# A change to a kernel

A Trainium2 kernel in Tile. Each change is traced through the code before it is run; then its result is given, and at the end why.

## The inputs

From the reference program:

~~~python
D_MODEL = 1024
BATCH = 1
SEQ = 2048
DEPTH = 1
HEAD_DIM = 64
MIX_WIDTH = D_MODEL
FOX_HEADS = (MIX_WIDTH // 2) // HEAD_DIM
SWA_Q_HEADS = (MIX_WIDTH // 2) // HEAD_DIM
SWA_KV_HEADS = 2
SWA_GROUP = SWA_Q_HEADS // SWA_KV_HEADS
WINDOW = 128
Q_BLOCK = 128
ROPE_THETA = 10000.0
RMS_EPS = 1e-6
FOX_W = FOX_HEADS * HEAD_DIM
SWA_W = SWA_Q_HEADS * HEAD_DIM
SWA_KV_W = SWA_KV_HEADS * HEAD_DIM
IN_SIZES = (FOX_W, FOX_W, FOX_W, FOX_HEADS, FOX_W, SWA_W, SWA_KV_W, SWA_KV_W, SWA_W)
IN_WIDTH = FOX_W * 4 + FOX_HEADS + SWA_W * 2 + SWA_KV_W * 2
kernel_name = "hybrid_fox_swa_sink_parallel_heads"
_drawn_inputs = setup_inputs
def setup_inputs(seed: int = 0) -> dict:
    key = jax.random.key(seed)
    ks = jax.random.split(key, 12)
    x = jax.random.normal(ks[0], (BATCH, SEQ, D_MODEL), jnp.float32)
    c = jax.random.normal(ks[1], (BATCH, D_MODEL), jnp.float32)
    positions = jnp.broadcast_to(jnp.arange(SEQ, dtype=jnp.int32)[None, :], (BATCH, SEQ))
    w_ada = jax.random.normal(ks[2], (DEPTH, D_MODEL, 3 * D_MODEL), jnp.float32) * (0.5 * D_MODEL ** -0.5)
    b_ada = jax.random.normal(ks[3], (DEPTH, 3 * D_MODEL), jnp.float32) * 0.02
    g_pre = 1.0 + 0.1 * jax.random.normal(ks[4], (DEPTH, D_MODEL), jnp.float32)
    w_in = jax.random.normal(ks[5], (DEPTH, D_MODEL, IN_WIDTH), jnp.float32) * D_MODEL ** -0.5
    b_fgate = jax.random.uniform(ks[6], (DEPTH, FOX_HEADS), jnp.float32, 1.0, 4.0)
    sinks = jax.random.normal(ks[7], (DEPTH, SWA_Q_HEADS), jnp.float32)
    w_out = jax.random.normal(ks[8], (DEPTH, MIX_WIDTH, D_MODEL), jnp.float32) * MIX_WIDTH ** -0.5
    g_post = 1.0 + 0.1 * jax.random.normal(ks[9], (DEPTH, D_MODEL), jnp.float32)
    return {"x": x, "c": c, "positions": positions, "w_ada": w_ada, "b_ada": b_ada,
            "g_pre": g_pre, "w_in": w_in, "b_fgate": b_fgate, "sinks": sinks,
            "w_out": w_out, "g_post": g_post}
def setup_inputs(seed=0):
    import zlib
    import numpy as np
    out = dict(_drawn_inputs(seed))
    spreads = {}
    factors = {'sinks': 8.0}
    for name, (base, spread) in spreads.items():
        noise = np.random.default_rng([zlib.crc32(name.encode()), seed]).standard_normal(out[name].shape)
        drawn = base * np.exp(spread * noise) if base else spread * noise
        out[name] = __import__('jax').numpy.asarray(drawn.astype(out[name].dtype))
    for name, factor in factors.items():
        out[name] = (out[name] * factor).astype(out[name].dtype)
    return out
~~~

## The kernel

This version passes the check below. Parts that the changes do not touch are left out, as marked.

~~~python
import math
from contextlib import ExitStack
import concourse.bass as bass
import concourse.tile as tile
from concourse import mybir
from concourse.bass_isa import ReduceOp
from concourse.masks import make_identity
from concourse._compat import with_exitstack
F32 = mybir.dt.float32
F16 = mybir.dt.float16
BF16 = mybir.dt.bfloat16
I32 = mybir.dt.int32
# ... lines 13 to 15 left out
P = 128
S = 2048
D = 1024
KT = D // P
NB = S // P
CH = 512
NCH = S // CH
HALF = 1024
EPS = 1e-6
PS_SCALE = 2.0 ** -25
NEG = -1.0e30
VB = P + 8
# ... lines 28 to 30 left out
XM, XR, VW = 66, 69, 129
# ... lines 32 to 52 left out
):
    nc = tc.nc
    V, A, G, PE, SP = nc.vector, nc.scalar, nc.gpsimd, nc.tensor, nc.sync
# ... lines 56 to 59 left out
    dram = ctx.enter_context(tc.tile_pool(name="dram", bufs=1, space=DRAM))
    bkx = ExitStack()
    ps_bk = bkx.enter_context(tc.tile_pool(name="ps_bk", bufs=1, space=PSUM, reuse_waits="tile"))
    psx = ExitStack()
    ps_x = psx.enter_context(tc.tile_pool(name="ps_x", bufs=5, space=PSUM, reuse_waits="tile"))
    const = ctx.enter_context(tc.tile_pool(name="const", bufs=1))
    small = ctx.enter_context(tc.tile_pool(name="small", bufs=4))
    o_d = [dram.tile([CH, D], F32, name="o_d0")] + [dram.tile([4, 2, P, D], F16, name=f"o_d{t}") for t in range(1, NCH)]
# ... lines 68 to 71 left out
    def pow2_floor(dst, src, bits_tag):
        t = sm(1, bits_tag)
        V.tensor_scalar(t[:], src, 1.0e-30, None, op0=ALU.max)
        V.tensor_scalar(dst.bitcast(I32), t[:].bitcast(I32), 0x7F800000, None, op0=ALU.bitwise_and)
    def rsqrt_mean(dst, ss, n):
        for _ in rsqrt_parts(dst, ss, n):
            pass
    def rsqrt_parts(dst, ss, n, more=None):
# ... lines 80 to 89 left out
        for it in range(3):
# ... lines 91 to 97 left out
            y2 = dst if it == 2 else sm(n, "rs_y")
            V.scalar_tensor_tensor(y2[:], t[:], 1.5, y[:], op0=ALU.add, op1=ALU.mult)
            y = y2
    def root_scale(dst, ss):
        h = small.tile([P, 1], I32, tag="rs_h", name="sc_h")
        V.tensor_scalar(h[:], ss.bitcast(I32), 1, None, op0=ALU.logical_shift_right)
        V.tensor_scalar(dst.bitcast(I32), h[:], -1, 0x5F3759DF + (15 << 23), op0=ALU.mult, op1=ALU.add)
    right = ExitStack()
    hpx = ExitStack()
    hlate = ctx.enter_context(tc.tile_pool(name="hlate", bufs=1))
    hpool = hpx.enter_context(tc.tile_pool(name="hpool", bufs=1))
    wpool = right.enter_context(tc.tile_pool(name="wpool", bufs=2, side="right"))
    wpq = right.enter_context(tc.tile_pool(name="wpq", bufs=1, side="right"))
    mxp = right.enter_context(tc.tile_pool(name="mxp", bufs=3, side="right"))
    early = ExitStack()
    def early_pool(name, bufs):
        return early.enter_context(tc.tile_pool(name=name, bufs=bufs, side="right", reuse_waits="tile"))
# ... lines 115 to 117 left out
    swc = swx.enter_context(tc.tile_pool(name="swc", bufs=1))
    hT = [(hpool if i < 2 else hlate).tile([P, 2, KT, CH], F16, name=f"hT{i}") for i in range(NCH)]
# ... lines 120 to 126 left out
    identh = const.tile([P, P], F16, name="identh")
# ... lines 128 to 149 left out
    bk = [ps_bk.tile([P, CH], F32, name=f"bk{n}") for n in range(3)]
    held, order_ = set(), [0, 1, 2]
    def bank(hold=False):
        n = next(n for n in order_ if n not in held)
        order_.remove(n)
        order_.append(n)
        if hold:
            held.add(n)
        return n
    def release(n):
        held.discard(n)
        order_.remove(n)
        order_.append(n)
# ... lines 163 to 170 left out
    wq = {}
    kaps_seen = []
    first = ("kb", "vb", "zb0")
    def w_load(key, pieces, eng=None):
        width = VB if key == "vb" else P
        raw = (vbw if key == "vb" else wpool).tile([P, KT, width], F32, tag="wraw", name=f"wr_{key}")
# ... lines 177 to 180 left out
        wq[key] = [raw]
    def w_max(key):
        mx = sm(1, "w_mx")
        V.tensor_reduce(mx[:], wq[key][0][:], axis=AX.XY, op=ALU.max, apply_absolute_value=True)
# ... lines 185 to 187 left out
        wq[key].append(md)
    def w_back(key):
        mxr = mxp.tile([P, P], F32, tag="mxr", name="mxr")
        G.dma_start(mxr[:], wq[key].pop().rearrange("p o -> (p o)").partition_broadcast(P))
        wq[key].append(mxr)
    def w_scale(key):
        floor = key[:2] == "qk"
        raw, mxr = wq[key]
        if key in first:
            mx2 = mxr
        else:
            mx2 = sm(1, "w_mx2")
            V.tensor_reduce(mx2[:], mxr[:], axis=AX.X, op=ALU.max)
        pw = sm(1, "w_pw")
        pow2_floor(pw[:], mx2[:], "w_p2")
        if floor:
            V.tensor_tensor(pw[:], pw[:], pfl[:], op=ALU.max)
        sw = sm(1, "w_sw")
        V.reciprocal(sw[:], pw[:])
        V.tensor_scalar(sw[:], sw[:], 2.0 ** 14, None, op0=ALU.mult)
        wq[key] = [raw, pw, sw]
    def w_high(key):
# ... lines 210 to 216 stand in the diff
        raw, pw, sw, whl = wq[key]
        ks = slice(KT * part // parts, KT * (part + 1) // parts)
        V.scalar_tensor_tensor(whl[:, 1, ks], raw[:, ks], sw[:], whl[:, 0, ks], op0=ALU.mult, op1=ALU.subtract)
        if part == parts - 1:
            wq[key] = whl
            pws[key] = pw
    def w_split(key):
        w_scale(key)
        w_high(key)
        w_low(key, 0, 1)
    def o_store(on, pool, ci, rows_, cols_, eng, lag):
        if ci == 0:
            eng.dma_start(o_d[0][rows_, cols_].rearrange("(u p) c -> p u c", p=P), on)
            return
        u0, u1 = rows_.start // P, rows_.stop // P
        oh = pool.tile([P, u1 - u0, 2, on.shape[-1]], F16, tag="oh", name="oh")
        def low():
            V.tensor_tensor(oh[:, :, 1], on, oh[:, :, 0], op=ALU.subtract)
            eng.dma_start(o_d[ci][u0:u1, :, :, cols_].rearrange("u n p c -> p (u n) c"),
# ... lines 236 to 241 stand in the diff
        return const.tile([P, 1], F32, name=name)
    def w_done(key):
        kind, j = key[:2], key[2:]
        pw = pws[key]
        if kind == "qk":
            kap = kappa(pw, key)
            scl[key] = col(f"scl_{key}")
            V.tensor_scalar(scl[key][:], kap[:], kap[:], 0.125, op0=ALU.mult, op1=ALU.mult)
            isc[key] = col(f"isc_{key}")
            V.reciprocal(isc[key][:], scl[key][:])
        elif kind == "qb":
            kap = kappa(pw, key)
            scl[key] = col(f"scl_{key}")
            V.tensor_scalar(scl[key][:], kap[:], kaps["kb"][:], 0.125, op0=ALU.mult, op1=ALU.mult)
        elif kind == "va":
            kaps[key] = kappa(pw, key)
        else:
            czs[key] = col(f"cz_{key}")
            V.tensor_scalar(czs[key][:], pw[:], pH[:], 2.0 ** -29, op0=ALU.mult, op1=ALU.mult)
            n = int(j) + (4 if kind == "zb" else 0)
            V.tensor_tensor(fac8[:, n:n + 1], kaps["vb" if kind == "zb" else f"va{j}"][:], czs[key][:], op=ALU.mult)
    def pieces(key):
        kind, j = key[:2], int(key[2:] or 0)
        if kind == "vb":
            return [(OFF_VB, P), (OFF_FA, 8)]
        if kind == "qk":
            return [(OFF_QA + j * 64, 64), (OFF_KA + j * 64, 64)]
        return [({"qb": OFF_QB, "kb": OFF_KB, "va": OFF_VA, "za": OFF_ZA, "zb": OFF_ZB}[kind] + j * P, P)]
    def proj_units(key, ci, evac):
        st_ = {}
        def unit(k):
            if k == 0:
                st_[0] = bank(True)
            whl, ps = wq[key], bk[st_[0]][:]
            for n, (a, b) in enumerate(((0, 0), (0, 1), (1, 0))):
                PE.matmul(ps, whl[:, a, k, :], hT[ci][:, b, k, :],
                          start=(k == 0 and n == 0), stop=(k == KT - 1 and n == 2))
# ... lines 279 to 306 stand in the diff
            def mul():
                V.scalar_tensor_tensor(t[:], t[:], 1.0, ps, op0=ALU.add, op1=ALU.mult)
                free()
                G.dma_start(z_d[kt, :, ci * CH:(ci + 1) * CH], t[:])
            after(1, lambda: A.activation(t[:], ps, AF.Tanh, scale=czs[key][:]))
            after(2, mul)
        return evac
    xt, rstd, xlate = {}, {}, {}
    def load_x(t):
        if t // 4 == 1:
            xt[t] = hT[3][:, (t % 4) // 2, 4 * (t % 2):4 * (t % 2) + 4, :].rearrange("p k n -> p (k n)").bitcast(F32)
        else:
            xt[t] = (xlate["pool"] if t >= 12 else xin).tile([P, D], F32, tag="xt", name=f"xt{t}")[:]
        SP.dma_start(xt[t], xs[t * P:(t + 1) * P, :])
    def squares(ci, us=range(4)):
        if ci not in rstd:
            rstd[ci] = sm(4, "ss"), sm(4, "rst")
        for u in us:
            junk = hst.tile([P, D], BF16, tag="junk", name="junk", bufs=1)
            A.activation(junk[:], xt[ci * 4 + u], AF.Square, accum_out=rstd[ci][0][:, u:u + 1])
    def root(ci):
        ss, rst = rstd[ci]
        rsqrt_mean(rst, ss[:], 4)
    def normal(ci, us=range(4)):
        for u in us:
# ... lines 332 to 336 left out
    def turn(ci, k):
        px = ps_x.tile([P, CH], F32, tag="x", name="px")
        for u in range(4):
            PE.transpose(px[:, u * P:(u + 1) * P], xt[ci * 4 + u][:, k * P:(k + 1) * P], ident[:])
        hf = hst.tile([P, CH], F32, tag="hf", name="hf")
        hi, lo = hT[ci][:, 0, k, :], hT[ci][:, 1, k, :]
        def scaled():
            for dst in ([hi] if k % 2 == 0 else []) + [hf[:]]:
                A.activation(dst, px[:], AF.Identity, scale=Gp[:, k:k + 1], bias=Shp[:, k:k + 1])
        def split():
            if k % 2:
                V.tensor_copy(hi, hf[:])
            V.tensor_tensor(lo, hf[:], hi, op=ALU.subtract)
# ... lines 350 to 354 left out
    def spread(g):
        gr, gc = slice(32 * g, 32 * g + 32), slice(g * CH, (g + 1) * CH)
        for r in range(4):
            rr = slice(32 * r, 32 * r + 32)
# ... lines 359 to 361 left out
    st = start.enter_context(tc.tile_pool(name="start", bufs=1, reuse_waits="tile"))
    wad = start.enter_context(tc.tile_pool(name="wad", bufs=8, reuse_waits="tile"))
    with tc.manual_schedule():
# ... lines 365 to 383 left out
        for key in first[:2]:
# ... lines 385 to 389 left out
        PE.transpose(bk[0][:, :P], rows[:], ident[:])
        cols = st.tile([P, 40], F32, name="cols")
        V.tensor_copy(cols[:], bk[0][:, :40])
# ... lines 393 to 399 left out
        pm = {1: [ps_x.tile([P, CH], F32, tag="x", name="pm") for _ in range(2)], 0: [bk[1], bk[2]]}
        acc = [st.tile([P, D], F32, name=f"acc{n}") for n in range(2)]
        def ada_mm(half, lhsT, rows_, begin, end):
            for n in range(2):
                PE.matmul(pm[half][n][:], lhsT, rows_[:, n * CH:(n + 1) * CH], start=begin, stop=end)
# ... lines 405 to 414 left out
        def ada_col(half, dst):
            for n in range(2):
# ... lines 417 to 419 left out
                V.tensor_reduce(dst[:, 4 * n:4 * n + 4], dg, axis=AX.X, op=ALU.add)
# ... lines 421 to 480 left out
        for n, key in enumerate(first[:2]):
            V.tensor_reduce(mx3[:, n:n + 1], wq[key][0][:], axis=AX.XY, op=ALU.max, apply_absolute_value=True)
        PE.transpose(bk[0][0:2, 0:P], mx3[:], ident[:])
# ... lines 484 to 487 left out
        V.tensor_reduce(m3[:], bk[0][0:2, 0:P], axis=AX.X, op=ALU.max)
        dg3 = st.tile([2, 2], F32, name="dg3")
        V.tensor_scalar(dg3[:], ident[0:2, 0:2], m3[:], None, op0=ALU.mult)
        PE.matmul(bk[0][:, P:P + 2], ones[0:2, :], dg3[:], start=True, stop=True)
# ... lines 492 to 496 left out
        V.tensor_copy(mxs[:, 0:2], bk[0][:, P:P + 2])
        for n, key in enumerate(first[:2]):
            wq[key].append(mxs[:, n:n + 1])
        w_scale("kb")
        w_scale("vb")
        w_high("kb")
        w_high("vb")
# ... lines 504 to 515 left out
        w_low("kb", 0, 1)
        w_low("vb", 0, 1)
# ... lines 518 to 529 left out
        PE.transpose(bk[0][0:1, 0:P], bmx[:], ident[:])
        bm = st.tile([1, 1], F32, name="bm")
        V.tensor_reduce(bm[:], bk[0][0:1, 0:P], axis=AX.X, op=ALU.max)
        PE.matmul(bk[0][:, P:P + 1], ones[0:1, :], bm[:], start=True, stop=True)
        pow2_floor(pH[:], bk[0][:, P:P + 1], "p2t")
# ... lines 535 to 539 left out
        root1 = rsqrt_parts(rstd[1][1], rstd[1][0][:], 4)
        for k in range(KT):
            turned[k][0]()
            turned[k][1]()
            if k >= 2:
                next(root1, None)
            if k + 5 < KT:
                turned.append(turn(0, k + 5))
        V.tensor_reduce(mxs[:, 2:3], wq["zb0"][0][:], axis=AX.XY, op=ALU.max, apply_absolute_value=True)
        for key in ("kb", "vb"):
            kaps[key] = kappa(pws[key], key)
        V.tensor_scalar(kf[:], kaps["vb"][:], PS_SCALE, None, op0=ALU.mult)
        normal(1, (0, 1))
        spread(0)
        for t in range(8, 12):
            load_x(t)
    start.close()
    fx, abp = {}, None
    def open_fox():
        nonlocal abp
        xlx.close()
        abp = swa_pool("abp", 4)
# ... lines 562 to 567 stand in the diff
        fx["crow"] = fxv.tile([P, P], F16, name="crow")
        for ap, val in ((vt[:, :, :, 64:65], 1.0), (cst[:], 0.0), (fx["lk"][:], 0.0), (fx["lq"][0][:], 0.0),
                        (fx["lq"][1][:], 0.0), (cst[:, 64:65], XA), (cst[:, 65:66], XB),
                        (cst[:, 66:67], XA), (cst[:, 67:68], XB), (cst[:, 68:69], XC)):
            V.memset(ap, val)
    def const_turn():
# ... lines 574 to 583 stand in the diff
    op_ = swa_pool("op", 3)
    onp = swa_pool("onp", 2)
    stp = swa_pool("stp", 2)
    kvp = swa_pool("kvp", 1)
    swt = swa_pool("swt", 1)
    fap = swa_pool("fap", 1)
    xlx = ExitStack()
    xlate["pool"] = xlx.enter_context(tc.tile_pool(name="xlate", bufs=4, reuse_waits="tile"))
    fl = fap.tile([P, NB, 8], F32, name="fl")
    kst = [kvp.tile([P, 2, S], F16, name=f"kst{g}") for g in range(2)]
    vb = kvp.tile([P, NB, 2, P], F16, name="vb")
    def evac_rope(ci, finish, pool):
        cols_ = slice(ci * CH, (ci + 1) * CH)
        def evac(ps, free):
            qf = swt.tile([P, CH], F32, tag="qf", name="qf")
            qs = swt.tile([P, CH], F32, tag="qs", name="qs")
            qc = op_.tile([P, CH], F32, tag="tz", name="qc")
            stg = (pool or abp).tile([P, 2, CH], F16, tag="st", name="stb")
            def copy():
                A.activation(qf[:], ps, AF.Copy, scale=PS_SCALE)
                for r in range(4):
                    SP.dma_start(qs[32 * r:32 * r + 32, :], qf[32 * (r ^ 1):32 * (r ^ 1) + 32, :])
            def cos():
                V.scalar_tensor_tensor(qc[:], ps, PS_SCALE, cosT[:, cols_], op0=ALU.mult, op1=ALU.mult)
# ... lines 608 to 620 left out
    def kb_units(ci):
        cols_ = slice(ci * CH, (ci + 1) * CH)
# ... lines 623 to 626 left out
        return proj_units("kb", ci, evac_rope(ci, finish, stp))
    def vb_units(ci):
        st_ = {}
        def unit(n_):
            u = n_ // 2
            if n_ % 4 == 0:
                st_[u // 2] = bank(True)
            whl, o = wq["vb"], (u % 2) * VB
            ps = bk[st_[u // 2]][:, o:o + VB]
            for k in range(4 * (n_ % 2), 4 * (n_ % 2) + 4):
                for n, (a, b) in enumerate(((0, 0), (1, 0), (0, 1))):
                    PE.matmul(ps, hT[ci][:, a, k, u * P:(u + 1) * P], whl[:, b, k, :],
                              start=(k == 0 and n == 0), stop=(k == KT - 1 and n == 2))
            if n_ % 4 == 3:
                t0, n = 4 * ci + 2 * (u // 2), st_[u // 2]
                ps2 = bk[n][:, 0:2 * VB].rearrange("p (t c) -> p t c", t=2)
                def high():
                    for h in range(2):
                        A.activation(vb[:, t0:t0 + 2, h, 0:64], ps2[:, :, 64 * h:64 * h + 64], AF.Copy, scale=PS_SCALE)
                def low():
                    for h in range(2):
                        V.scalar_tensor_tensor(vb[:, t0:t0 + 2, h, 64:128], ps2[:, :, 64 * h:64 * h + 64], PS_SCALE,
                                               vb[:, t0:t0 + 2, h, 0:64], op0=ALU.mult, op1=ALU.subtract)
                    V.scalar_tensor_tensor(fl[:, t0:t0 + 2, :], ps2[:, :, P:VB], kf[:],
                                           bfg[:].unsqueeze(1).broadcast_to([P, 2, 8]), op0=ALU.mult, op1=ALU.add)
                    release(n)
                after(1, high)
                after(2, low)
        return [lambda n=n: unit(n) for n in range(8)]
    def gates():
# ... lines 657 to 665 left out
        def sums():
            lsf = nf[:].rearrange("p t h -> p (t h)")
            held_ = bank(True)
            pc = bk[held_][:]
            PE.matmul(pc[:, 0:P], triu[:], lsf, start=True, stop=True)
            PE.matmul(pc[:, P:2 * P], ones[:], lsf, start=True, stop=True)
# ... lines 672 to 674 left out
            release(held_)
# ... lines 676 to 693 left out
        fx["sums"] = sums()
    ab = {}
    def qb_units(j, ci):
        def finish(stg):
            ab[j, ci] = stg
        return proj_units(f"qb{j}", ci, evac_rope(ci, finish, None))
    class Pair:
        def __init__(self, j, i):
            self.j, self.i, self.g = j, i, j // 2
            self.blocks = [(i + e, max(i + e - 1, 0), 1 + min(i + e, 1)) for e in range(2)]
            self.at = [0, 2 * self.blocks[0][2]]
            self.nt = 2 * sum(b[2] for b in self.blocks)
        def scores(self):
            self.pss = ps_s.tile([P, 2, CH], F32, tag="s", name="pss")
            q = ab[self.j, self.i // 4]
            for e, (i, k0, nk) in enumerate(self.blocks):
                qo, o = (i % 4) * P, e * 2 * P
                for n, (a, b) in enumerate(((0, 0), (0, 1), (1, 0))):
                    for h in range(2):
                        r = slice(64 * h, 64 * h + 64)
                        PE.matmul(self.pss[:, h, o:o + nk * P], q[r, a, qo:qo + P],
# ... lines 715 to 729 left out
        def exps(self):
            self.rs = sm(4, "b_rs")
            for e, (i, k0, nk) in enumerate(self.blocks):
                for h in range(2):
                    p, c = self.sm_[:, e, h, :nk * P + 1], slice(2 * e + h, 2 * e + h + 1)
                    A.activation(p, p, AF.Exp, bias=self.nb[:, c], accum_out=self.rs[:, c])
        def turn(self):
            nt = self.nt
            px = ps_t.tile([P, 8, P], F32, tag="t", name="pxb")
            for e, (i, k0, nk) in enumerate(self.blocks):
                for h in range(2):
                    for b in range(nk):
                        PE.transpose(px[:, self.at[e] + h * nk + b, :], self.sm_[:, e, h, b * P:(b + 1) * P], ident[:])
            self.ptt = ptp.tile([P, 2, 8, P], F16, tag="pt", name="ptb")
            hi, lo = self.ptt[:, 0, 0:nt, :], self.ptt[:, 1, 0:nt, :]
            def low():
                V.tensor_tensor(lo, px[:, 0:nt, :], hi, op=ALU.subtract)
                self.rinv = sm(4, "b_ri")
                V.reciprocal(self.rinv[:], self.rs[:])
            after(1, lambda: A.activation(hi, px[:, 0:nt, :], AF.Copy))
            after(2, low)
        def pv(self):
            j, i = self.j, self.i
            po = ps_pv.tile([P, 4, 64], F32, tag="pv", name="pob")
            for e, (i_, k0, nk) in enumerate(self.blocks):
                for h in range(2):
                    for b in range(nk):
                        for n, (pp_, vv) in enumerate(((0, 0), (0, 1), (1, 0))):
                            PE.matmul(po[:, 2 * e + h, :], self.ptt[:, pp_, self.at[e] + h * nk + b, :],
                                      vb[:, k0 + b, self.g, 64 * vv:64 * vv + 64],
                                      start=(b == 0 and n == 0), stop=(b == nk - 1 and n == 2))
            def out_():
                on = onp.tile([P, 2, P], F32, tag="on", name="on")
                V.tensor_tensor(on[:].rearrange("p e (h d) -> p (e h) d", h=2), po[:],
                                self.rinv[:].unsqueeze(2).broadcast_to([P, 4, 64]), op=ALU.mult)
                o_store(on[:], onp, i // 4, slice((i % 4) * P, (i % 4 + 2) * P), slice((4 + j) * P, (5 + j) * P), G, 1)
# ... lines 766 to 772 stand in the diff
                                           (9, lambda: w_high(key)), (7, lambda: w_low(key, 0)),
# ... lines 774 to 779 stand in the diff
                    if n >= 3:
                        events.setdefault((13, 13, 14, 15, 16)[n - 3], []).append(f)
                else:
                    events.setdefault(max(at - lead, n), []).append(f)
        if key not in pkeys:
            pkeys.append(key)
# ... lines 786 to 795 stand in the diff
        PE.transpose(bk[2][0:1, 0:P], mxs[:, 2:3], ident[:])
        V.tensor_reduce(mz[:], bk[2][0:1, 0:P], axis=AX.X, op=ALU.max)
    def z_all():
        PE.matmul(bk[2][:, P:P + 1], ones[0:1, :], mz[:], start=True, stop=True)
        V.tensor_copy(mxs[:, 2:3], bk[2][:, P:P + 1])
        wq["zb0"].append(mxs[:, 2:3])
    at_slice(10, z_row)
    at_slice(12, z_all)
    for u in (2, 3):
        at_slice(11 + u, lambda u=u: normal(1, (u,)))
    at_slice(1, lambda: [load_x(t) for t in range(12, 16)])
    for ci in range(NCH):
        n0 = len(punits)
        add("kb", kb_units(ci))
        add("vb", vb_units(ci))
        if ci < 3:
            add(*others[ci])
            mine, punits[n0:] = punits[n0:], []
            at_ = ([14, 16, 17, 18, 19, 20, 21, 22], [6, 8, 10, 12, 14, 16, 18, 20], [6, 7, 9, 10, 12, 13, 15, 16])[ci]
            for n, u in enumerate(mine):
                punits.append(u)
# ... lines 817 to 820 left out
                    at_slice(n0 + (3 if ci else 9) + u, lambda ci=ci, u=u: squares(ci + 2, (u,)))
                    at_slice(len(punits) - (0 if ci else 10) + u, lambda ci=ci, u=u: normal(ci + 2, (u,)))
                at_slice(len(punits) - 13, lambda ci=ci: root(ci + 2))
            at_slice(n0 + 12, lambda ci=ci: spread(ci + 1))
    n0 = len(punits)
    at_slice(n0, lambda: open_fox())
    at_slice(n0 + 8, gates)
    add("qb0", qb_units(0, 0))
    add(*others[3])
    add("qb0", qb_units(0, 1))
    add(*others[4])
    N_PRO = len(punits)
    for n in range(4):
        at_slice(N_PRO + 20 + 3 * n, lambda: next(fx["sums"], None))
    qbs = [(f"qb{c_ // 4}", qb_units(c_ // 4, c_ % 4)) for c_ in range(2, 16)]
    n_o = 5
    for n, (key, us) in enumerate(qbs):
        add(key, us)
        lim = 5 + 5 * (n + 1) // 4 if n + 1 < len(qbs) else len(others)
        for key2, us2 in others[n_o:lim]:
            add(key2, us2)
# ... lines 842 to 849 stand in the diff
            T = Ts[hd % 2]
            stg = stp.tile([P, 2, CH], F16, tag="st", name="stq")
            def lo():
                V.scalar_tensor_tensor(stg[:, 1, :], ps, PS_SCALE, stg[:, 0, :], op0=ALU.mult, op1=ALU.subtract)
                free()
                SP.dma_start(T[0:64, 0:2, cols_], stg[0:64, 0, :].unsqueeze(1).broadcast_to([64, 2, CH]))
                SP.dma_start(T[64:128, 3, cols_], stg[64:128, 0, :])
                SP.dma_start(T[0:64, 2:4, cols_], stg[64:128, :, :])
                SP.dma_start(T[64:128, 1, cols_], stg[0:64, 1, :])
            after(1, lambda: A.activation(stg[:, 0, :], ps, AF.Copy, scale=PS_SCALE))
            after(2, lo)
        return evac
    def qk_units(hd, ci):
        return proj_units(f"qk{hd}", ci, evac_qk(hd, ci))
    def za_units(hd, n):
        j, ci = hd // 2, 2 * (hd % 2) + n
        return proj_units(f"za{j}", ci, evac_z(j, f"za{j}", ci))
# ... lines 867 to 874 stand in the diff
            if part in (3, 5):
                add(f"za{(hd - 1) // 2}", za_units(hd - 1, (part - 3) // 2))
            else:
                add(f"qk{hd}", qk_units(hd, (0, 1, 2, 0, 3)[part]))
    add("qk7", qk_units(7, 0))
    add("za3", za_units(6, 0))
    add("qk7", qk_units(7, 1))
    add("qk7", qk_units(7, 2))
    add("za3", za_units(6, 1))
    N_OPEN = len(punits)
    add("qk7", qk_units(7, 3))
    N_LAST = len(punits)
    for n in range(2):
        add("za3", za_units(7, n))
    windows = [Pair(j, i) for j in range(4) for i in range(0, NB, 2)]
    pos = [0]
    def fill(n, each=None):
        for _ in range(n):
            for f in events.pop(pos[0], []):
                f()
            punits[pos[0]]()
# ... lines 896 to 965 left out
    def fox_pool(name, bufs, **kw):
        return fox.enter_context(tc.tile_pool(name=name, bufs=bufs, reuse_waits="tile", **kw))
# ... lines 968 to 970 left out
    bk += [ps_bx.tile([P, CH], F32, name=f"bk{n}") for n in (3, 4)]
    order_ += [3, 4]
    foxl, foxo = ExitStack(), ExitStack()
    op_ = foxl.enter_context(tc.tile_pool(name="opa", bufs=2, reuse_waits="tile"))
    stp = foxl.enter_context(tc.tile_pool(name="stpa", bufs=3, reuse_waits="tile"))
    fxq = fox_pool("fxq", 1, side="right")
    gat = fox_pool("gat", 1, side="right")
    fxr = fox_pool("fxr", 3, side="right")
    cmask = gat.tile([P, CH], BF16, name="cmask")
    fxs = ExitStack()
    fxp = fxs.enter_context(tc.tile_pool(name="fxp", bufs=3, side="right", reuse_waits="tile"))
    fxh = fxs.enter_context(tc.tile_pool(name="fxh", bufs=3, side="right", reuse_waits="tile"))
# ... lines 983 to 988 left out
    def gate_use(k):
        if k == 0:
            V.tensor_scalar(gacc[:], gw[k][:], sil[:, 0:1], None, op0=ALU.mult)
        elif k < KT:
            V.scalar_tensor_tensor(gacc[:], gw[k][:], sil[:, k:k + 1], gacc[:], op0=ALU.mult, op1=ALU.add)
        elif k == KT:
            for n in range(2):
                cc = slice(n * CH, (n + 1) * CH)
                pg = bk[bank()][:]
                PE.matmul(pg, ones[:], gacc[:, cc], start=True, stop=True)
# ... lines 999 to 1002 left out
    def const_rows(n, eng):
        for slot, r0, r1 in ((0, 64, 66), (2, 66, 68), (0, 68, 69)):
            eng.dma_start(Ts[n][r0:r1, slot, :].rearrange("p (u q) -> p u q", q=P),
                          fx["crow"][r0:r1, :].unsqueeze(1).broadcast_to([r1 - r0, NB, P]))
    def ext_rows(cols, w, places):
        px = bk[bank()][:]
        PE.matmul(px[0:LW, 0:P], cols, identh[:], start=True, stop=True)
        rw = fxr.tile([48, P], F16, tag="rw", name="rw")
        def put():
            A.activation(rw[0:w, :], px[0:w, 0:P], AF.Copy)
            for c0, n, dst in places:
                SP.dma_start(dst, rw[c0:c0 + n, :])
        after(1, put)
    vt, lk, lq = fx["vt"], fx["lk"], fx["lq"]
    Ts = [fxq.tile([P, 4, S], F16, name=f"T{n}") for n in range(2)]
# ... lines 1018 to 1032 left out
    def max_units(hd, ci):
        T = Ts[hd % 2]
        def seg(u, pc):
# ... lines 1036 to 1040 left out
            mx = bk[bank()][:]
            PE.matmul(mx[:, :w], T[0:XM, 0, i * P:(i + 1) * P], T[0:XM, 2, pc * CH:pc * CH + w],
# ... lines 1043 to 1064 left out
        us = [lambda u=u, pc=pc: seg(u, pc) for u in range(4) for pc in range(ci + 1)]
        us[-1] = lambda f=us[-1]: (f(), rows())
        return us, ext
    class Step:
        def __init__(self, hd, ci, blocks, first, last):
            self.hd, self.ci, self.first, self.last = hd, ci, first, last
            self.blocks, o = [], 0
            for b in blocks:
                u0 = max(0, b - 4 * ci)
                self.blocks.append((b, u0, o))
                o += CH - u0 * P
            self.w = o
        def scores(self):
            T, ci = Ts[self.hd % 2], self.ci
            self.st = ps_st.tile([P, 2 * CH], F32, tag="st", name="sta")
            for b, u0, o in self.blocks:
                w = CH - u0 * P
                kb_ = slice(b * P, (b + 1) * P)
                qc = slice(ci * CH + u0 * P, (ci + 1) * CH)
                diag = b >= 4 * ci
                PE.matmul(self.st[:, o:o + w], T[:, 3, kb_], T[:, 1, qc], start=True, stop=False)
                PE.matmul(self.st[:, o:o + w], T[0:XR, 2, kb_], T[0:XR, 0, qc], start=False, stop=not diag)
                if diag:
                    PE.matmul(self.st[:, o:o + P], identb[:], dmaskT[:], start=False, stop=True)
# ... lines 1089 to 1091 left out
        def high(self):
            self.ph = fxh.tile([P, 2, 2 * CH], F16, tag="ph", name="pha")
# ... lines 1094 to 1096 left out
        def pv(self):
# ... lines 1098 to 1101 left out
            for n, (b, u0, o) in enumerate(self.blocks):
                for u in range(u0, 4):
                    pq = slice(o + (u - u0) * P, o + (u - u0 + 1) * P)
                    PE.matmul(po[:, u, :], ph[:, 0, pq], vt[:, b, hd, 0:65],
                              start=(self.first and n == 0 and u == 0), stop=False)
                    PE.matmul(po[:, u, 0:64], ph[:, 0, pq], vt[:, b, hd, 65:VW], start=False, stop=False)
                    PE.matmul(po[:, u, :], ph[:, 1, pq], vt[:, b, hd, 0:65], start=False,
                              stop=(self.last and n == len(self.blocks) - 1))
            if self.last:
# ... lines 1111 to 1114 left out
                o_store(on[:], op_, self.ci, slice(0, CH), slice(hd * 64, (hd + 1) * 64), SP, 1 if hd == 7 else 2)
        po_ = {}
    steps = []
    for hd in range(8):
        for ci in range(NCH):
            bl = [[b, b + 1] for b in range(0, 4 * ci + 4, 2)]
            steps += [Step(hd, ci, b, n == 0, n == len(bl) - 1) for n, b in enumerate(bl)]
    NS = len(steps) // 8
    munits, ext = [], None
    for hd in range(8):
        for ci in range(NCH):
            us, ext2 = max_units(hd, ci)
            munits += us[:4] + ([ext] if ext else []) + us[4:]
            ext = ext2
    munits += [lambda: None, lambda: None, ext]
    M_HEAD, M_LEAD, PV_LAG = 44, 34, 2
    def w_slot(n):
        return oio["w"][:, n // KT, n % KT, :]
    def open_out():
        nonlocal op_, stp
        foxl.close()
# ... lines 1136 to 1142 stand in the diff
        V.reciprocal(fm[:], fm[:])
        V.tensor_tensor(ysc[:], wrt[:], fm[:], op=ALU.mult)
        V.tensor_scalar(wsc[:], fac8[:], ysc[:], None, op0=ALU.mult)
    w_raw, ozp = {}, None
    def w_out_load(m):
        k, cc = m % KT, slice((m // KT) * CH, (m // KT + 1) * CH)
        if m < KT:
            w_raw[m] = stp.tile([P, CH], F32, tag="st", name=f"wo{m}")
        else:
            w_raw[m] = hT[3][:, k // 4, 2 * (k % 4):2 * (k % 4) + 2, :].rearrange("p k n -> p (k n)").bitcast(F32)
        SP.dma_start(w_raw[m][:], w_out0[k * P:(k + 1) * P, cc])
    def xy(n):
        return hT[2][:, n // 2, 4 * (n % 2):4 * (n % 2) + 4, :].rearrange("p k n -> p (k n)").bitcast(F32)
    def w_out_split(m):
        k, cc = m % KT, slice((m // KT) * CH, (m // KT + 1) * CH)
        raw, hi = w_raw.pop(m), w_slot(k)[:, cc]
# ... lines 1159 to 1164 stand in the diff
        def load(self):
            t = self.t
            rows_ = slice(t * P, (t + 1) * P)
            n = t % 2 if t < 4 or t % 4 > 1 else 2 + t % 2
            T, n = Ts[n // 2], n % 2
            if T is Ts[0]:
                o, z = T[:, n, :], T[:, 2 + n, :]
            else:
                o, z = T[:, 2 * n, :], T[:, 2 * n + 1, :]
            if t < 4:
                self.o = o.bitcast(F32)
                SP.dma_start(self.o, o_d[0][rows_, :])
            else:
                self.oT = o.rearrange("p (l k n) -> p l k n", l=2, k=KT)
                for n in range(2):
                    SP.dma_start_transpose(self.oT[:, n], o_d[t // 4][t % 4, n])
            self.z = z.bitcast(F32).rearrange("p (k n) -> p k n", k=KT)
            SP.dma_start(self.z, z_d[:, :, rows_].rearrange("k p n -> p k n"))
        def turn(self, lag):
            if self.t < 4:
                px = [bk[bank()][:].rearrange("p (k n) -> p k n", k=4) for _ in range(2)]
                for k in range(KT):
                    PE.transpose(px[k // 4][:, k % 4, :], self.o[:, k * P:(k + 1) * P], ident[:])
            self.hl = wpool.tile([P, 2, KT, P], F16, tag=("whl", "wraw")[self.t % 2], name="oz")
            self.sc = sm(1, "w_pw")
            hi, lo = self.hl[:, 0], self.hl[:, 1]
# ... lines 1191 to 1197 left out
                of = ozp.tile([P, KT, P], F32, tag="of", name="of")
                V.tensor_tensor(of[:], self.oT[:, 0], self.oT[:, 1], op=ALU.add)
                V.tensor_tensor(self.z, of[:], self.z, op=ALU.mult)
            def squares_():
                junk = stp.tile([P, KT, P], BF16, tag="st", name="zj")
                A.activation(junk[:], self.z, AF.Square, accum_out=gs[:])
            def scale_():
                pg = bk[bank()][:, 0:1]
                PE.matmul(pg, ones[:], gs[:], start=True, stop=True)
# ... lines 1207 to 1213 left out
            after(lag + 1, lambda: A.activation(hi, self.z, AF.Copy, scale=self.sc[:]))
            after(lag + 2, lambda: V.scalar_tensor_tensor(lo, self.z, self.sc[:], hi, op0=ALU.mult, op1=ALU.subtract))
        def last(self, k):
            h, w = k // 4, CH // 2
            cc = slice(CH + h * w, CH + (h + 1) * w)
# ... lines 1219 to 1221 left out
            if k % 4 == 0:
                self.b = bank(True)
            b = self.b
            py = bk[b][:, 0:w]
            for k2 in range(2 * (k % 4), 2 * (k % 4) + 2):
                for m_, (i, j) in enumerate(((0, 0), (0, 1), (1, 0))):
                    PE.matmul(py, self.hl[:, i, k2, :], w_slot(8 * j + k2)[:, cc],
# ... lines 1229 to 1231 left out
            def evac():
                junk = stp.tile([P, 2, CH], BF16, tag="st", name="yj")
                V.scalar_tensor_tensor(self.y[:, cc], py, self.inv[:], gacc[:, cc], op0=ALU.mult, op1=ALU.mult)
                A.activation(junk[:, 0, 0:w], py, AF.Square, scale=self.inv[:], accum_out=self.ss[:, 1 + h:2 + h])
                release(b)
# ... lines 1237 to 1246 left out
        def product(self, n, k):
            if n == 1 and self.t == NB - 1:
                return self.last(k)
            cc = slice(n * CH, (n + 1) * CH)
            if k == 0:
                self.b = bank(True)
# ... lines 1253 to 1257 left out
            py, b = bk[self.b][:], self.b
            for m_, (i, j) in enumerate(((0, 0), (0, 1), (1, 0))):
                PE.matmul(py, self.hl[:, i, k, :], w_slot(8 * j + k)[:, cc],
# ... lines 1261 to 1263 left out
            def evac():
                if n == 0:
                    self.y = xy(2 + self.t % 2)
                junk = stp.tile([P, 2, CH], BF16, tag="st", name="yj")
                V.scalar_tensor_tensor(self.y[:, cc], py, self.inv[:], gacc[:, cc], op0=ALU.mult, op1=ALU.mult)
                A.activation(junk[:, 0, :], py, AF.Square, scale=self.inv[:], accum_out=self.ss[:, n:n + 1])
                release(b)
# ... lines 1271 to 1279 left out
        def store(self):
            y, rst = self.y, self.rst
            parts = 2 if self.t == NB - 1 else 1
            for n in range(parts):
                cc = slice(n * D // parts, (n + 1) * D // parts)
# ... lines 1285 to 1310 left out
    with tc.manual_schedule():
# ... lines 1312 to 1319 left out
        pw_ = bk[bank()][:, 0:1]
        PE.matmul(pw_, ones[:], wsum[:], start=True, stop=True)
# ... lines 1322 to 1414 left out
        ozp = ozx.enter_context(tc.tile_pool(name="ozp", bufs=2, side="right", reuse_waits="tile"))
# ... lines 1416 to 1419 left out
    foxo.close()
    fox.close()
    bkx.close()
    right.close()
_INS = ["x", "c", "positions", "w_ada", "b_ada", "g_pre", "w_in", "b_fgate", "sinks", "w_out", "g_post"]
_OUTS = [((1, S, D), "float32")]
def kernel(**inputs):
# ... lines 1427 to 1433 left out
    for name in _INS:
        a = _np.ascontiguousarray(inputs[name])
        arrays[f"in_{name}_dram"] = a
        args.append(nc.dram_tensor(f"in_{name}_dram", a.shape, _mybir.dt.from_np(a.dtype), kind="ExternalInput").ap())
    freq = _np.array([[10000.0 ** (-(j % 32) / 32.0)] for j in range(P)], _np.float32)
    arrays["in_freq_dram"] = freq
    args.append(nc.dram_tensor("in_freq_dram", freq.shape, _mybir.dt.from_np(freq.dtype), kind="ExternalInput").ap())
    for i, (shape, dtype) in enumerate(_OUTS):
        dt = _mybir.dt.from_np(_np.dtype(dtype))
        args.append(nc.dram_tensor(f"out_{i}_dram", shape, dt, kind="ExternalOutput").ap())
# ... lines 1444 to 1447 left out
~~~

## The check

Each version is built for the chip and then run in the instruction-level simulator with its race detector on. The run must end, and the outputs must be finite and agree with the reference within bounds. A version can fail by a data race, a semaphore race, a deadlock, NaN or inf, wrong values, a read of memory that it has not written, or a refusal by the build. The simulator fills memory that was never written with NaN and refuses most reads of bytes that still belong to an earlier tile. Tile gives a tile its slot at its first write; tiles of one tag take their slots in the order in which the code first writes them, while other ready work may be reordered; a deadlock over slots is found when the kernel is built.

## Change 1, to the kernel above

~~~diff
--- before.py
+++ after.py
@@ -210,7 +210,13 @@
         raw, pw, sw = wq[key]
         width = VB if key == "vb" else P
         pool = vbw if key == "vb" else wpq if key[0] in "qk" else wpool
-        whl = pool.tile([P, 2, KT, width], F16, tag="whl", name=f"wh_{key}")
+        if key[:2] == "va":
+            j = int(key[2:])
+            if j % 2 == 0:
+                wv[j // 2] = fx["wv"].tile([P, 2, KT, 2 * P], F16, tag="whl", name=f"wh_va{j}")
+            whl = wv[j // 2][:, :, :, (j % 2) * P:(j % 2 + 1) * P]
+        else:
+            whl = pool.tile([P, 2, KT, width], F16, tag="whl", name=f"wh_{key}")
         A.activation(whl[:, 0], raw[:], AF.Identity, scale=sw[:])
         wq[key].append(whl)
     def w_low(key, part, parts=2):
@@ -236,6 +242,7 @@
                           oh[:].rearrange("p u n c -> p (u n) c"))
         after(lag, lambda: A.activation(oh[:, :, 0], on, AF.Copy))
         after(lag + 1, low)
+    wv = {}
     pws = {}
     scl, isc, czs, kaps = {}, {}, {}, {}
     def col(name):
@@ -279,28 +286,29 @@
             if k == KT - 1:
                 evac(ps, lambda: release(st_[0]))
         return [lambda k=k: unit(k) for k in range(KT)]
-    def value_units(key, ci, dst):
+    def value_units(p, ci, vt):
         st_ = {}
         def unit(n_):
-            if n_ == 0:
-                st_[0] = bank(True)
-            whl, ps = wq[key], bk[st_[0]][:]
-            u = n_ // 2
-            for k in range(4 * (n_ % 2), 4 * (n_ % 2) + 4):
+            u, m = n_ // 4, n_ // 8
+            if n_ % 8 == 0:
+                st_[m] = bank(True)
+            ps = bk[st_[m]][:]
+            for k in range(2 * (n_ % 4), 2 * (n_ % 4) + 2):
                 for n, (a, b) in enumerate(((0, 0), (1, 0), (0, 1))):
-                    PE.matmul(ps[:, u * P:(u + 1) * P], hT[ci][:, a, k, u * P:(u + 1) * P], whl[:, b, k, :],
-                              start=(k == 0 and n == 0), stop=(k == KT - 1 and n == 2))
-            if n_ == 7:
-                hi, lo = dst()
-                pv4 = ps.rearrange("p (t h d) -> p t h d", t=4, h=2)
+                    PE.matmul(ps[:, (u % 2) * 2 * P:(u % 2 + 1) * 2 * P], hT[ci][:, a, k, u * P:(u + 1) * P],
+                              wv[p][:, b, k, :], start=(k == 0 and n == 0), stop=(k == KT - 1 and n == 2))
+            if n_ % 8 == 7:
+                t0, heads = 4 * ci + 2 * m, slice(4 * p, 4 * p + 4)
+                hi, lo = vt[:, t0:t0 + 2, heads, 0:64], vt[:, t0:t0 + 2, heads, 65:VW]
+                pv4 = ps.rearrange("p (t h d) -> p t h d", t=2, h=4)
                 after(1, lambda: A.activation(hi, pv4, AF.Copy, scale=PS_SCALE))
                 def low():
-                    for h in range(2):
-                        V.scalar_tensor_tensor(lo[:, :, h], pv4[:, :, h], PS_SCALE, hi[:, :, h],
+                    for t in range(2):
+                        V.scalar_tensor_tensor(lo[:, t], pv4[:, t], PS_SCALE, hi[:, t],
                                                op0=ALU.mult, op1=ALU.subtract)
-                    release(st_[0])
+                    release(st_[m])
                 after(2, low)
-        return [lambda n=n: unit(n) for n in range(8)]
+        return [lambda n=n: unit(n) for n in range(16)]
     def evac_z(kt, key, ci):
         def evac(ps, free):
             t = op_.tile([P, CH], F32, tag="tz", name="tz")
@@ -562,6 +570,7 @@
         early.close()
         fxv = right.enter_context(tc.tile_pool(name="fxv", bufs=1, side="right", reuse_waits="tile"))
         vt = fx["vt"] = fxv.tile([P, NB, 8, VW], F16, name="vt")
+        fx["wv"] = right.enter_context(tc.tile_pool(name="wv", bufs=1, side="right", reuse_waits="tile"))
         fx["lk"] = fxv.tile([P, LW], F16, name="lk")
         fx["lq"] = [fxv.tile([P, LW], F16, name=f"lq{n}") for n in range(2)]
         fx["cst"] = cst = fxv.tile([P, XR], F16, name="cst")
@@ -574,10 +583,14 @@
         px = bk[bank()][:]
         PE.matmul(px[0:XR, 0:P], fx["cst"][:], identh[:], start=True, stop=True)
         after(1, lambda: A.activation(fx["crow"][64:XR, :], px[64:XR, 0:P], AF.Copy))
-    def va_units(j, ci):
-        rows_ = slice(4 * ci, 4 * ci + 4)
-        heads = slice(2 * j, 2 * j + 2)
-        return value_units(f"va{j}", ci, lambda: (fx["vt"][:, rows_, heads, 0:64], fx["vt"][:, rows_, heads, 65:VW]))
+    def va_units(p, ci):
+        us = [lambda n=n: va_group(p, ci)[n]() for n in range(16)]
+        return us[:8], us[8:]
+    va_made = {}
+    def va_group(p, ci):
+        if (p, ci) not in va_made:
+            va_made[p, ci] = value_units(p, ci, fx["vt"])
+        return va_made[p, ci]
     swa = ExitStack()
     def swa_pool(name, bufs, **kw):
         return swa.enter_context(tc.tile_pool(name=name, bufs=bufs, reuse_waits="tile", **kw))
@@ -766,7 +779,10 @@
             after(1, out_)
     pkeys, punits = [], []
     def add(key, us):
-        if key not in pkeys and key not in ("kb", "vb"):
+        if key in ("va01", "va23"):
+            for j in key[2:]:
+                add(f"va{j}", [])
+        elif key not in pkeys and key not in ("kb", "vb"):
             at = len(punits) - {"za3": 4}.get(key, 20 if key[:2] == "za" else 0)
             for n, (lead, f) in enumerate(((42, lambda: w_load(key, pieces(key))), (31, lambda: w_max(key)),
                                            (21, lambda: w_back(key)), (12, lambda: w_scale(key)),
@@ -774,6 +790,8 @@
                                            (5, lambda: w_low(key, 1)), (4, lambda: w_done(key)))):
                 if n >= 4 and key[:2] in ("qk", "za"):
                     lead -= 1
+                if key in ("va0", "va2"):
+                    lead += 48
                 if n < 4 and key in ("qb0", "zb1"):
                     lead += (16, 14, 12, 4)[n]
                 if key == "zb0":
@@ -786,10 +804,12 @@
         punits.extend(us)
     events = {}
     others = []
-    for kind, j in (("zb", 0), ("zb", 1), ("va", 0), ("zb", 2), ("zb", 3), ("va", 1), ("va", 2)):
+    for kind, j in (("zb", 0), ("zb", 1), ("va", 0), ("zb", 2), ("zb", 3), ("va", 1)):
         key = f"{kind}{j}"
-        others += [(key, va_units(j, ci) if kind == "va" else proj_units(key, ci, evac_z(4 + j, key, ci)))
-                   for ci in range(NCH)]
+        if kind == "va":
+            others += [(("va01", "va23")[j], us) for ci in range(4 - 2 * j) for us in va_units(j, ci)]
+        else:
+            others += [(key, proj_units(key, ci, evac_z(4 + j, key, ci))) for ci in range(NCH)]
     def at_slice(n, f):
         events.setdefault(n, []).append(f)
     def z_row():
@@ -842,8 +862,8 @@
         n_o = lim
     N_SWA = len(punits)
     at_slice(N_SWA - 40, const_turn)
-    for ci in range(2):
-        add("va3", va_units(3, ci))
+    for us in va_units(1, 2):
+        add("va23", us)
     def evac_qk(hd, ci):
         cols_ = slice(ci * CH, (ci + 1) * CH)
         def evac(ps, free):
@@ -867,8 +887,8 @@
     for ci in range(NCH):
         add("qk0", qk_units(0, ci))
     N_QK0 = len(punits)
-    for ci in range(2, NCH):
-        add("va3", va_units(3, ci))
+    for us in va_units(1, 3):
+        add("va23", us)
     N_V3 = len(punits)
     for hd in range(1, 7):
         for part in range(6):
@@ -1136,7 +1156,7 @@
         hpx.close()
         wo = foxo.enter_context(tc.tile_pool(name="wo", bufs=1, reuse_waits="tile"))
         op_ = foxo.enter_context(tc.tile_pool(name="opo", bufs=2, reuse_waits="tile"))
-        stp = foxo.enter_context(tc.tile_pool(name="stpo", bufs=4, reuse_waits="tile"))
+        stp = Quarters(fx["wv"].tile([P, 2, KT, 2 * P], F16, tag="whl", name="sv"))
         oio["w"] = wo.tile([P, 2, KT, D], F16, name="wohl")
         fm = sm(1, "w_p2")
         V.tensor_reduce(fm[:], fac8[:], axis=AX.X, op=ALU.max)
@@ -1159,6 +1179,17 @@
         A.activation(hi, raw[:], AF.Copy, scale=wsc[:, k:k + 1])
         V.scalar_tensor_tensor(w_slot(8 + k)[:, cc], raw[:], wsc[:, k:k + 1], hi, op0=ALU.mult, op1=ALU.subtract)
     oio = {}
+    class Quarters:
+        def __init__(self, whole):
+            self.flat, self.n = whole[:].rearrange("p a k n -> p (a k n)"), 0
+        def tile(self, shape, dtype, **kw):
+            v = self.flat[:, self.n * HALF:(self.n + 1) * HALF]
+            self.n = (self.n + 1) % 4
+            if dtype == F32:
+                return v.bitcast(F32)
+            if dtype == BF16:
+                v = v.bitcast(BF16)
+            return v.rearrange("p (a b) -> p a b", a=shape[1])
     class Out:
         def __init__(self, t):
             self.t = t
~~~

### Trace

1. The hunks, in order.
- `w_high`: `va` keys write a column half of `wv[j // 2]`, a [P, 2, KT, 256] F16 tile, tag "whl", pool `fx["wv"]`.
- `wv = {}` is added.
- `value_units`: 16 units, two held banks, 256-column matmuls, `vt` slices of 2 blocks by 4 heads.
- `open_fox`: new right-side pool "wv", `bufs=1`.
- `va_units` returns two lazy lists of 8 units.
- `add`: keys "va01" and "va23" register two keys each; va0 and va2 get `lead += 48`.
- `others`: va01 for ci 0..3, va23 for ci 0..1; `("va", 2)` is dropped.
- va23 ci 2 and ci 3 replace the va3 units.
- `open_out`: `stp` becomes `Quarters` over tile "sv" of the "wv" slot; pool "stpo" goes.
- `Quarters.tile` hands out four views in rotation.

2. Matmuls. `u = n_ // 4` runs 0..3 and `m = n_ // 8` runs 0..1. Unit 0 takes a bank and does k 0,1 into columns 0:256; unit 3 does k 6,7 and stops. Unit 4 (u = 1) starts columns 256:512. Does that second `start` spoil the first group? The Trainium skill, "PSUM — Partial Sum Buffer", states that a first matmul clears the written-bits of the bank but not the data. The group of u = 0 ended at unit 3 and gets no later matmul, so its sums stay. Units 8..15 repeat this in `st_[1]`. The output is 256 fp32 columns, inside one bank.

3. Evacuation. At `n_ = 7`, `t0 = 4*ci`; at `n_ = 15`, `t0 = 4*ci + 2`. `pv4` is [P, 2, 4, 64] = 512 columns, t = `u % 2`. Column `(j % 2)*128 + 64*h'` of `wv[p]` belongs to head `2j + h'`, which is `4p + h`, matching `slice(4 * p, 4 * p + 4)`. The per-key scale stays with its half, and `fac8` uses `kaps[f"va{j}"]` as before. `lo[:, t]` and `pv4[:, t]` are [P, 4, 64], with one PSUM input. `m`, `hi`, `lo` are locals of each call, so `release(st_[m])` frees the right bank. Coverage: va01 ci 0..3, va23 ci 0,1 in `others`, ci 2 and 3 later: all 16 blocks, all 8 heads.

4. Positions in `punits`. `others` held 7×4 = 28 entries; now 4+4+8+4+4+4 = 28, each of 8 units. Counting only the printed appends, the prologue gives 3×24+16 = 88, so `open_fox` fires at 88 and `N_PRO` = 88+32 = 120 in this count. With `lim = 5 + 5*(n+1)//4` = 6, 7, 8, 10, 11, 12, 13, 15, 16, 17, 18, 20, 21, 28:
- others[5] 128, [6] 144, [7] 160, [8] 176, [9] 184, [10] 200, [11] 216, [12] 232, [13] 248, [14] 256, [15] 272..279.
- [16] 288, [17] 304, [18] 320, [19] 328, [20] 344, the last qb at 352, [21] 360, [22] 368, [23] 376, [24] 384 up to [27] 408, `N_SWA` = 416.

5. Does `fx["wv"]` exist before `w_high("va0")`? `add("va01")` runs at 176. va0 leads are 90, 79, 69, 60, 57, 55, 53, 52: load at 86, high at 119, lows at 121 and 123. 119 is after 88, so the pool is open. va1: load 134, high 167, lows 169 and 171, all before the first read at 176. Both halves of `wv[0]` are written by then. For va23 at 384: va2 load 294, high 327, lows 329 and 331; va3 high 375, lows 377 and 379.

6. The single slot of "wv". `wv[1]` is first written at 327; the last read of `wv[0]` is unit 279. No later line reads `wv[0]`, so the release precedes the write in program order and no cycle forms. "sv" is first written after `open_out`, behind va23 ci 3, which ends at `N_V3`.

7. Tag "wraw", `bufs=2`: do the moved loads overfill it? A raw tile lives from load to the second `w_low`. qb1 is first added at n = 2, position 152 (load 110, low 147); qb2 at n = 6, position 224 (182..219); qb3 at n = 10, position 296 (254..291). qb0 at 88 has lead 58 (30..83); zb1 is others[4] at 112, lead 58 (54..107).
- va0 86..123 takes qb0's slot, freed at 83.
- qb1 110..147 follows zb1's 107.
- va1 134..171 follows va0's 123.
- zb2 (288): 246..283; qb3 254..291; va2 294..331; zb3 (344): 302..339; va3 342..379.
- qk0 is added at 416+16 = 432, as before: load 390.
At most two are live at each point. The margins are three slices, which explains the 48.

8. Tag "mxr", `bufs=3`: `w_back` to `w_scale` spans 9 slices (va0 107..116, va1 155..164, va2 315..324, zb3 323..332); never more than two live.

9. Small-pool tags "w_pw" and "w_sw", `bufs=4`. `pw` of va0 is made at 116 and read by `w_done` at 124; its life is 8 slices as for the other keys. `kappa` is left out of the print.

10. `Quarters` sizes. The tile is 2×8×256 = 4096 F16 per partition, four quarters of `HALF` = 1024 F16 = 2 KiB.
- `[P, CH], F32`: `bitcast(F32)` gives 512 columns.
- `[P, KT, P], BF16`: a = 8, b = 128.
- `[P, 2, CH], BF16`: a = 2, b = 512.
- `[P, 2, CH], F16` for `evac_qk`: a = 2.
All fit exactly. Offsets are multiples of 2 KiB, so fp32 alignment holds.

11. Rotation: a pool would hold a fifth tile back until a slot is released, while `Quarters` hands the bytes out regardless. Can a live view be overwritten? The junk tiles are written once and never read. The live users are `w_raw[m]` for m < 8, from `w_out_load` to `w_out_split`, and `stg` if an `evac_qk` comes after `open_out`. The calls lie in lines 1322 to 1414, which are left out. From the printed lines: with `bufs=4`, five live tiles of tag "st" in program order might have blocked the old build, so its pass suggests, but does not prove, that at most four were live. Rotation equals that pool when views die in the order they are handed out, as loads followed by splits do. A run of junk calls between a load and its split could wrap onto it; nothing printed shows such an interleaving.

12. Ordering within "sv". Each view is an access of one tile, so Tile orders the load DMA, the `A.activation` and `V.scalar_tensor_tensor` reads, and the next write to the quarter. Every view is written under "sv" before it is read: the DMA fills all 512 columns of `raw`.

13. Space. The right side gains 8 KiB from slice 88 to the end; the out phase loses the 8 KiB of "stpo". The total cannot be formed from the print. Pool order holds: "wv" is entered on `right` after "fxv" and closes with it.

14. Weighing. No printed line leads to a fault. Banks, indices and slot orders close in steps 2 to 8. The riskiest new access is the first write of `wv[1]` at 327 into the only slot, closed by va01 ending at 279, together with the wrap of `Quarters`, bounded by `% 4` against the former four slots. The remaining risks are 8 KiB more SBUF in the attention phases and the unseen order of step 11. The forecast is a pass.

Verdict before the run: it passes the check (chance of passing: 77 in 100).

### Result

The version passed the check. It also gave the right result on a Trainium2 chip.

## Why change 1 passed

A near version deadlocked:

~~~text
DeadlockException: Deadlock detected!
Tile wr_va1_1953 (needed by I-1954, InstDMACopy from kernel.py::179) is waiting for a slot of tag 'wraw' of pool 'wpool' (bufs=2); all of that tag's slots are held by wr_qb1_1749, wr_va0_1824.
If the tiles on a line above must be live at the same time, raise bufs= for their tag or give some of them another tag.
  line 1475, in kernel: with _tile.TileContext(nc) as tc:
~~~

From that version to this one:

~~~diff
--- before.py
+++ after.py
@@ -792,5 +792,5 @@
                     lead -= 1
                 if key in ("va0", "va2"):
-                    lead += 18
+                    lead += 48
                 if n < 4 and key in ("qb0", "zb1"):
                     lead += (16, 14, 12, 4)[n]
~~~

The tightest place is tag "wraw" of `wpool`, `bufs=2`. A raw tile holds its slot from `w_load` to the second `w_low`, so a third load needs one of two live tiles to be finished. This rule comes from the code and the message. `add("va01")` registers va0 and va1 at the same position, so this version moves va0 earlier.

Counting from the printed lines, va01 enters at slice 176 and qb1 at 152. qb1's raw lives 110..147, and va1 loads at 176 − 42 = 134.

With `lead += 18`, va0 lives 116..153. At 134 both slots are taken, as the message says: `wr_va1_1953` waits, and `wr_qb1_1749` and `wr_va0_1824` hold the slots. The cycle likely closes on VectorE: `w_max` of va1 (145) needs that load, while the last `w_low` of qb1 (147) and of va0 (153) come after it. The message does not name these instructions. The build found the deadlock, so no program existed.

With `lead += 48`, va0 lives 86..123. It starts after qb0's release at 83 and ends 11 slices before va1's load, which then meets only qb1. va2 lives 294..331, beside zb3 (302..339), and va3 loads at 342.

The trace in hindsight. Step 7 decided it; its lifetimes recount correctly from the printed lines, and with va0 at 116..153 instead they give the message's pair. One phrase there is false: "The margins are three slices" holds for va0 (83 to 86) and qb1 (107 to 110), while va1 has 11 (123 to 134). Step 8's "spans 9 slices" is 17 for qb0 and zb1; two live still holds. Step 9's "8 slices as for the other keys" is also too broad: from `w_scale` to `w_done` it is 12 for qb0 and zb1 (leads 16 and 4) and 9 for the `qk` and `za` keys (leads 12 and 3). Step 14 ranked the `wv[1]` write riskiest; the near version broke at "wraw". Step 4's 88 rests on left-out lines that may add units; later gaps are unaffected. Step 11 rested on left-out calls, and step 13 formed no total. The pass settles the space, and the right result on the chip shows no wrap of `Quarters` onto live data in that run.

To carry over. When a change moves or merges the points at which weight loads are scheduled, list for each tile of the shared tag the slice of its first write and of its last read. Check that no more than `bufs` are live at any load.
